# A change to a kernel

A Trainium2 kernel in Tile. Each change is traced through the code before it is run; then its result is given, and at the end why.

## The inputs

From the reference program:

~~~python
D_MODEL = 1024
BATCH = 1
SEQ = 256
DEPTH = 2
HEAD_DIM = 64
BRANCH_WIDTH = 512
N_BRANCH = 4
SSM_HEADS = 8
SSM_HEAD_DIM = 64
SSM_INNER = SSM_HEADS * SSM_HEAD_DIM
SSM_GROUPS = 2
SSM_STATE = 128
SSM_CONV = 4
SSM_CHUNK = 256
SSM_CONV_CH = SSM_INNER + 2 * SSM_GROUPS * SSM_STATE
FOX_HEADS = 8
MOBA_HEADS = 8
MOBA_BLOCK = 256
MOBA_TOPK = 3
MOBA_Q_BLOCK = 64
DSA_HEADS = 8
IDX_HEADS = 4
IDX_DIM = 64
DSA_TOPK = 256
Q_BLOCK = 128
ROPE_THETA = 10000.0
FFN_HIDDEN = -(-8 * D_MODEL // (3 * 256)) * 256
EPS = 1e-6
IN_SPLITS = (
    SSM_INNER, SSM_INNER, SSM_GROUPS * SSM_STATE, SSM_GROUPS * SSM_STATE, SSM_HEADS,
    FOX_HEADS * HEAD_DIM, FOX_HEADS * HEAD_DIM, FOX_HEADS * HEAD_DIM, FOX_HEADS,
    MOBA_HEADS * HEAD_DIM, MOBA_HEADS * HEAD_DIM, MOBA_HEADS * HEAD_DIM,
    DSA_HEADS * HEAD_DIM, DSA_HEADS * HEAD_DIM, DSA_HEADS * HEAD_DIM,
    IDX_HEADS * IDX_DIM, IDX_DIM, IDX_HEADS,
)
D_IN = sum(IN_SPLITS)
CTX_LEN = 256
GRID_W = 64
A_HEADS = 4
def setup_inputs(seed=0):
    out = dict(first_inputs(seed))
    for name, value in second_inputs(seed + 1).items():
        if name != "x":
            out[name + "_2"] = value
    return out
def setup_inputs(seed=0):
    import zlib
    import numpy as np
    out = dict(_drawn_inputs(seed))
    spreads = {}
    factors = {'b_gate': 4.639,
     'norm1_g_2': 3.804,
     'ln_v_g_2': 6.679,
     'ln_v_b_2': 8.0,
     'b_s_2': 8.0,
     'q_norm_g_2': 8.0,
     'k_norm_g_2': 8.0,
     'lam_q1_2': 3.173,
     'lam_k1_2': 197.168,
     'lam_q2_2': 6.094,
     'lam_k2_2': 189.168,
     'subln_g_2': 5.692,
     'conv_b_2': 8.0,
     'ln_c_g_2': 8.0,
     'ln_c_b_2': 37.693,
     'ffn_conv_b_2': 8.0,
     'norm2_g_2': 3.944}
    for name, (base, spread) in spreads.items():
        noise = np.random.default_rng([zlib.crc32(name.encode()), seed]).standard_normal(out[name].shape)
        drawn = base * np.exp(spread * noise) if base else spread * noise
        out[name] = jnp.asarray(drawn.astype(out[name].dtype))
    for name, factor in factors.items():
        out[name] = (out[name] * factor).astype(out[name].dtype)
    return out
~~~

## The kernel

This version passes the check below. Parts that the changes do not touch are left out, as marked.

~~~python
import math
from contextlib import ExitStack, contextmanager
import numpy as np
import concourse.bass as bass
import concourse.tile as tile
from concourse import mybir
F32 = mybir.dt.float32
FR = mybir.dt.float32r
AF = mybir.ActivationFunctionType
ALU = mybir.AluOpType
AX = mybir.AxisListType
PSUM = bass.MemoryType.PSUM
D = 1024
T = 256
HID = 2816
NH = HID // 128
# ... lines 17 to 22 left out
UNIT = 1024
# ... lines 24 to 32 left out
def n_units(key, w, cols, kt, per):
    out = []
    for k0 in range(0, kt, per):
        out.append((key + (k0,), w, k0, min(per, kt - k0), cols))
    return out
def first_units(l):
# ... lines 39 to 41 left out
    for nm, c in (("dq", C_DQ), ("dk", C_DK), ("dv", C_DV), ("mq", C_MQ), ("mk", C_MK), ("mv", C_MV)):
        u += n_units((nm,), w, rng(c, 512), 8, 2)
    for nm, c in (("fq", C_FQ), ("fk", C_FK)):
        u += [((nm, m), w, 0, 8, rng(c + 128 * m, 128)) for m in range(4)]
# ... lines 46 to 53 left out
    u += n_units(("cvv",), ("w_in_2", 0), rng(B_VV, 512), 8, 2) if l else n_units(("ck",), ("w_in_2", 0), rng(B_K, 512), 8, 2)
    for m in range(NH):
        u.append((("g", m), ("w_ffn_in", l), 0, 8, rng(128 * m, 128)))
        u.append((("up", m), ("w_ffn_in", l), 0, 8, rng(HID + 128 * m, 128)))
    for s in range(2):
        u += n_units(("fo", s), ("w_ffn_out", l), rng(512 * s, 512), NH, 2)
    if l == 0:
        u += n_units(("cq",), ("w_in_2", 0), rng(B_Q, 512), 8, 2)
    return u
def second_units(l):
    w = ("w_in_2", l)
    u = []
    for m in range(2):
        u.append((("ca", m), w, 0, 8, rng(B_CA + 128 * m, 128)))
        u.append((("cg", m), w, 0, 8, rng(B_CG + 128 * m, 128)))
    for nm, c in (("k", B_K), ("q", B_Q), ("vv", B_VV)):
        u += n_units((nm,), w, rng(c, 512), 8, 2)
    u += n_units(("v",), w, rng(B_V, 256), 8, 4)
    u += [(("u", m), w, 0, 8, rng(B_U + 128 * m, 128)) for m in range(2)]
    for s, k0 in wo_order(l):
        u.append((("wo", s, k0), ("w_out_2", l), k0, 2, rng(512 * s, 512)))
    for part in ffn_parts(l):
        for m in part:
            u.append((("g", m), ("w_gate_2", l), 0, 8, rng(128 * m, 128)))
            u.append((("up", m), ("w_val_2", l), 0, 8, rng(128 * m, 128)))
        for s in range(2):
            for k0 in range(part[0], part[-1] + 1, 2):
                u.append((("fo", s, k0), ("w_down_2", l), k0, min(2, part[-1] + 1 - k0), rng(512 * s, 512)))
    return u
def wo_order(l):
    late = [(s, k) for s in range(2) for k in (2, 4)]
    early = [(s, k) for s in range(2) for k in (0, 6)]
    return early + late if l else early[:2] + late[:2] + early[2:] + late[2:]
def ffn_parts(l):
    return (range(0, 11), range(11, 22)) if l == 0 else (range(0, NH),)
def unit_size(u):
    return u[3] * len(u[4])
class Pack:
# ... lines 92 to 95 left out
    def add(self, name, width, fn):
        self.at[name] = (self.n, width)
        self.items.append((name, fn))
# ... lines 99 to 102 left out
    def fill(self, inp):
        out = np.empty((128, self.n), np.float32)
        for name, fn in self.items:
            o, w = self.at[name]
            out[:, o:o + w] = fn(inp)
# ... lines 108 to 124 left out
def second_params(l):
# ... lines 126 to 132 left out
    for nm in ("lam_q1", "lam_k1", "lam_q2", "lam_k2"):
        p.add(nm, 64, lambda i, nm=nm: bc(i[nm + "_2"][l]))
# ... lines 135 to 139 left out
    p.add("fconv_w", 66, lambda i: i["ffn_conv_w_2"][l].reshape(3, NH, 128).transpose(2, 1, 0).reshape(128, 66))
    p.add("fconv_b", NH, lambda i: cols_of(i["ffn_conv_b_2"][l]))
# ... lines 142 to 177 left out
class Stream:
    def __init__(self, k, layers, ahead=3):
        self.k = k
        self.units = []
        for dram, units in layers:
            o = 0
            for u in units:
                self.units.append((u[0], unit_size(u), dram, o))
# ... lines 186 to 189 left out
    def _load(self):
        i = self.loaded
        _, n, dram, o = self.units[i]
# ... lines 193 to 196 left out
    def _split(self):
        i = self.split
        while self.loaded < len(self.units) and self.loaded <= i + 2:
# ... lines 200 to 202 left out
        hi = self.k.wp.tile([128, UNIT], FR, tag="hi", name=f"hi_{i}", bufs=self.k.HL)
        lo = self.k.wp.tile([128, UNIT], FR, tag="lo", name=f"lo_{i}", bufs=self.k.HL)
        with self.k.behind(self.k.SB):
            nc.scalar.activation(hi[:, :n], raw[:, :n], AF.Copy)
        eng = nc.gpsimd if self.k.lo_pool and i % self.k.lo_pool == 0 else nc.vector
        with self.k.behind(self.k.SB):
            eng.tensor_sub(lo[:, :n], raw[:, :n], hi[:, :n].bitcast(F32))
        self.parts[i] = (hi, lo)
        self.split += 1
    def pre(self, n=None):
        goal = min(len(self.units), self.used + (self.ahead if n is None else n))
        while self.split < goal:
            self._split()
    def next(self, key, hold=False):
        i = self.used
        assert self.units[i][0] == key, (self.units[i][0], key)
        self.pre(1)
        if not hold:
            self.pre()
        self.used += 1
        return self.parts.pop(i)
class Kern:
    RAW = 5
    GAP = 0
    MPOOL = (1,)
    BRF = 0
    WOSIDE = 2
# ... lines 230 to 235 stand in the diff
    SIDE2 = 5
    WM_AHEAD = 2
    HL = 3
    NSLOT = 20
    TMP = {256: 7, 576: 2, 512: 8}
    def __init__(self, nc, tc, ctx, dr, stop=None):
        self.nc, self.tc, self.dr = nc, tc, dr
        self.stop = stop
        e = ctx.enter_context
        self.cp = e(tc.tile_pool(name="const", bufs=1))
        self.wp = e(tc.tile_pool(name="wts", bufs=4))
        self.sp = e(tc.tile_pool(name="slots", bufs=self.NSLOT))
        self.tp = e(tc.tile_pool(name="tmp", bufs=3))
        self.mp = e(tc.tile_pool(name="psmm", bufs=4, space=PSUM))
        self.ap = e(tc.tile_pool(name="psax", bufs=4, space=PSUM))
        self.dp = e(tc.tile_pool(name="scratch", bufs=1, space=bass.MemoryType.DRAM))
        self.x = self.cp.tile([128, 2, D], F32, name="x")
        self.xc = self.cp.tile([128, 2, D], F32, name="xc")
        self.ident = self.cp.tile([128, 128], F32, name="ident")
        for h in range(2):
            for t in range(2):
                sl = slice(512 * h, 512 * h + 512)
                nc.sync.dma_start(self.x[:, t, sl], dr["x"][128 * t:128 * t + 128, sl])
        nc.sync.dma_start(self.ident, dr["ident"])
        self.ones = self.cp.tile([128, 1], F32, name="ones")
        nc.gpsimd.memset(self.ones, 1.0)
        self.nh = self.cp.tile([128, 1], F32, name="neghalf")
        nc.gpsimd.memset(self.nh, -0.5)
        self.par = {}
        self.uid = 0
# ... lines 266 to 272 stand in the diff
    @contextmanager
    def behind(self, on=True):
        with ExitStack() as es:
            for i in self.front if on else ():
                es.enter_context(self.tc.issue_after(i))
            yield
    def nm(self, s):
        self.uid += 1
        return f"{s}_{self.uid}"
    def slot(self, name, dtype=F32):
        return self.sp.tile([128, 1024], dtype, tag="s", name=self.nm(name))
    def tmp(self, name, n, dtype=F32, bufs=3):
        size = 512 if n == 384 else n
        return self.tp.tile([128, n], dtype, tag=f"t{size}", name=self.nm(name), bufs=self.TMP[size])
    def junk(self):
        return self.tp.tile([128, 512], mybir.dt.bfloat16, tag="t256", name=self.nm("junk"), bufs=self.TMP[256])
    def small(self, name, n, bufs=4):
        return self.tp.tile([128, n], F32, tag=f"m_{name}", name=self.nm(name), bufs=bufs)
    def mm_ps(self):
        return self.mp.tile([128, 512], F32, tag="mm", name=self.nm("mm"))
    def ax_ps(self):
        return self.ap.tile([128, 512], F32, tag="ax", name=self.nm("ax"))
    def row(self, name, l):
        t = self.tp.tile([128, D], F32, tag="row", name=self.nm("row"), bufs=2)
        self.nc.sync.dma_start(t, self.dr["rows"][ROW_AT[(name, l)]:ROW_AT[(name, l)] + 1, :].to_broadcast([128, D]))
        return t
    def params(self, which, l):
        p = first_params(l) if which == "f" else second_params(l)
        t = self.tp.tile([128, p.n], F32, tag="par" + which, name=self.nm("par"), bufs=1)
# ... lines 302 to 307 left out
    def split_ps(self, src, hi, lo, scale=None):
        nc = self.nc
        if scale is None:
            nc.scalar.activation(hi, src, AF.Copy)
            nc.vector.tensor_sub(lo, src, hi.bitcast(F32))
        else:
            nc.scalar.activation(hi, src, AF.Copy, scale=scale)
            nc.vector.scalar_tensor_tensor(lo, src, scale, hi.bitcast(F32), op0=ALU.mult, op1=ALU.subtract)
# ... lines 316 to 322 left out
    def norm_acts(self, ntok):
        per = 1024 // ntok
        out = []
        for _ in range(8 // per):
            hi, lo = self.slot("hThi", FR), self.slot("hTlo", FR)
            for k in range(per):
                o = slice(ntok * k, ntok * k + ntok)
                out.append((hi[:, o], lo[:, o]))
        return out
    def norm_T(self, x, q4, acts, tok0, gain, shift=None):
        with self.tc.high_priority(offset=self.HP if tok0 == 0 else self.GHP[1]):
            self.norm_T_body(x, q4, acts, tok0, gain, shift)
    def norm_T_body(self, x, q4, acts, tok0, gain, shift):
        nc = self.nc
        rs = self.inv_rms(q4)
        dg = self.tmp("dg", 256)
        nc.vector.tensor_mul(dg.rearrange("p (t c) -> p t c", t=2), self.ident[:, None, :].to_broadcast([128, 2, 128]),
                             rs[:, :, None].to_broadcast([128, 2, 128]))
        for kp in range(4):
# ... lines 342 to 347 left out
            for kk in range(2):
                k = 2 * kp + kk
                src = ps[:, 256 * kk:256 * kk + 256]
                hi, lo = (a[:, tok0:tok0 + 256] for a in acts[k])
                g = gain[:, k:k + 1]
                if shift is None:
                    a = nc.scalar.activation(hi, src, AF.Copy, scale=g)
                    b = nc.vector.scalar_tensor_tensor(lo, src, g, hi.bitcast(F32), op0=ALU.mult, op1=ALU.subtract)
                else:
                    v = self.tmp("nv", 256)
                    a = nc.scalar.activation(v, src, AF.Identity, scale=g, bias=shift[:, k:k + 1])
                    nc.vector.tensor_copy(hi, v)
                    b = nc.vector.tensor_sub(lo, v, hi.bitcast(F32))
                if k == self.FRONT:
                    self.front = [a.ins, b.ins]
    def run_side(self, n=1):
        for lane in self.lanes:
            for _ in range(n):
                while lane:
                    try:
                        next(lane[0])
                        break
                    except StopIteration:
                        lane.pop(0)
    def drain_side(self):
        while any(self.lanes):
            self.run_side()
    def finish(self, gen):
        while any(gen in lane for lane in self.lanes):
            self.run_side()
    def fill(self, n):
        for _ in range(n):
            self.filled += 1
            with self.behind():
                if self.filler is not None and next(self.filler, "end") == "end":
# ... lines 383 to 389 left out
    def proj_T(self, key, ps, acts, nk=8, width=128, m=0, part=None):
        hi, lo = self.st.next(key) if part is None else part
        for k in range(nk):
            o = k * width + 128 * m
            self.mm3(ps, (hi[:, o:o + 128], lo[:, o:o + 128]), acts[k], k == 0, k == nk - 1)
    def proj_T_held(self, keys, pss, acts, order):
        parts = [self.st.next(key, hold=True) for key in keys]
        for g in order:
            o = slice(256 * g, 256 * g + 256)
            sub = [(a[:, o], b[:, o]) for a, b in acts]
            for part, ps in zip(parts, pss):
                self.proj_T(None, ps[:, o], sub, part=part)
    def proj_N(self, key, acts, width, k0=0, per=2, side=1, kbs=None, ps=None, last=True, held=0):
        nt = acts[0][0].shape[-1] // 128
        first = ps is None
        ps = ps or [self.mm_ps() for _ in range(nt)]
        nk = len(acts)
        kbs = list(kbs or range(0, nk, per))
        def some(part, kb, ts):
            hi, lo = part
            for t in ts:
                tt = slice(128 * t, 128 * t + 128)
                for k in range(kb, min(nk, kb + per)):
                    o = (k - kb) * width
                    ah, al = acts[k]
                    self.mm3(ps[t][:, :width], (ah[:, tt], al[:, tt]), (hi[:, o:o + width], lo[:, o:o + width]),
                             first and k == kbs[0], last and k == min(nk, kbs[-1] + per) - 1)
        for kb in kbs[:len(kbs) - held]:
            some(self.st.next(key + (k0 + kb,)), kb, range(nt))
            self.run_side(side)
        if held:
            parts = [(self.st.next(key + (k0 + kb,), hold=True), kb) for kb in kbs[-held:]]
            for t in range(0, nt, nt // 2):
                for part, kb in parts:
                    some(part, kb, range(t, t + nt // 2))
        return ps
    def rope_nat(self, ps, dst, heads, cos, sin, halves):
        nc = self.nc
        w = heads * 64
        a = self.tmp("ra", 512)
# ... lines 430 to 433 left out
        b = self.tmp("rb", 512)
# ... lines 435 to 455 left out
    def post_norm(self, x, key, acts, gain):
# ... lines 457 to 459 left out
        for s in range(2):
            sl = slice(512 * s, 512 * s + 512)
            ps = self.proj_N(key(s), acts, 512)
# ... lines 463 to 466 left out
            for t in range(2):
                yg[s, t] = self.tmp("yg", 512)
                nc.vector.tensor_mul(yg[s, t], ps[t], gain[:, sl])
        self.fill(self.GAP)
        for s, t in ((0, 0), (0, 1), (1, 0), (1, 1)):
          with self.tc.high_priority(offset=self.HP):
            sl = slice(512 * s, 512 * s + 512)
# ... lines 474 to 486 left out
    def first_layer(self, x, x4, l, done=None):
        nc = self.nc
        P = self.params("f", l)
        hT = self.norm_acts(256)
        self.norm_T(x, x4, hT, 0, P["norm_mix_pre"])
        if done is not None:
# ... lines 493 to 503 left out
        causal = self.cst["causal"]
        rope = self.cst["rope"].rearrange("p (n t d) -> p n t d", n=4, t=2)
        hb = self.small("hb", 32, bufs=2)
        nc.vector.tensor_scalar(hb, P["b_gate"], 0.5, None, op0=ALU.mult)
        lane = self.lanes[0]
        ps = self.proj_N(("idx",), hT, 340, per=3)
        inat, wi, v16 = [], [], self.small("v16", 32, bufs=2)
        for t in range(2):
            n = self.tmp("inat", 384, bufs=2)
            self.rope_nat(ps[t], n[:, :320], 5, rope[:, 0, t], rope[:, 1, t], 1)
            nc.gpsimd.tensor_copy(n[:, 320:384], n[:, 256:320])
            w = self.small("wi", 4)
            nc.vector.tensor_scalar(w, ps[t][:, 320:324], 0.5, None, op0=ALU.mult)
            nc.vector.tensor_add(v16[:, 16 * t:16 * t + 16], ps[t][:, 324:340], P["dtff_b"])
            inat.append(n)
            wi.append(w)
        sel = self.small("sel", 384, bufs=1)
        g_idx = self.dsa_index(inat, wi, sel)
# ... lines 522 to 527 stand in the diff
            for t in range(2):
                nc.scalar.activation(v[:, 512 * t:512 * t + 512], ps[t], AF.Copy)
            return v
        def roped(key, scaled):
            ps = self.proj_N((key,), hT, 512)
            nat = self.slot(key + "n")
            for t in range(2):
                self.rope_nat(ps[t], nat[:, 512 * t:512 * t + 512], 8, rope[:, 2 * scaled, t], rope[:, 2 * scaled + 1, t], 1)
            return [nat[:, :512], nat[:, 512:]]
        def direct(key, scale):
            o = self.slot(key)
            for m in range(0, 4, 2):
                ps = self.mm_ps()
                for j in range(2):
                    self.proj_T((key, m + j), ps[:, 256 * j:256 * j + 256], hT)
                    self.run_side()
                nc.scalar.activation(o[:, 256 * m:256 * m + 512], ps, AF.Copy, scale=scale)
            return o
        ys = {}
        for n, (a, b, c) in ((3, ("dq", "dk", "dv")), (2, ("mq", "mk", "mv"))):
            qn = roped(a, 1)
            kn = roped(b, 0)
            qT, kT = self.slot(a), self.slot(b)
            self.transpose_to(qn, qT, 4)
            v = natural(c)
            self.transpose_to(kn, kT, 4)
            if n == 3:
                self.finish(g_idx)
            y = self.slot("y")
            m = sel if n == 3 else causal
            g = self.causal_attn(qT, kT, v, lambda h, m=m: (m[:, :128], [(m[:, 128:384],)]), y)
            lane.append(g)
            ys[n] = (y, g)
        qT = direct("fq", -0.125)
        kT = direct("fk", 1.0)
        v = natural("fv")
        self.finish(g_small)
        y = self.slot("y")
        g = self.fox(qT, kT, v, y)
        lane.append(g)
        ys[1] = (y, g)
        xbc = [self.slot("xbc") for _ in range(2)]
        for m in range(8):
# ... lines 571 to 573 left out
            self.proj_T(("xbc", m), u, hT)
# ... lines 575 to 581 left out
            self.run_side()
        zt = self.slot("z")
        for m in range(4):
            if m % 2 == 0:
                ps = self.mm_ps()
            self.proj_T(("z", m), ps[:, 256 * (m % 2):256 * (m % 2) + 256], hT)
            if m % 2:
                th = self.tmp("ra", 512)
                nc.scalar.activation(th, ps, AF.Tanh, scale=0.5)
                nc.vector.scalar_tensor_tensor(zt[:, 256 * (m - 1):256 * (m + 1)], th, 1.0, ps, op0=ALU.add, op1=ALU.mult)
            self.run_side()
        y = self.slot("y")
        g = self.ssm(P, xbc, zt, y)
        lane.append(g)
        ys[0] = (y, g)
        mg = [self.slot("mg") for _ in range(2)]
        for n in (3, 2, 1, 0):
            y, g = ys.pop(n)
            gt = [self.slot("gt") for _ in range(2)]
            for m in range(8):
# ... lines 602 to 604 left out
                self.proj_T(("gate", n, m), p, hT)
                nc.scalar.activation(gt[m // 4][:, 256 * (m % 4):256 * (m % 4) + 256], p, AF.Tanh, scale=0.5,
                                     bias=hb[:, 8 * n + m:8 * n + m + 1])
                self.run_side(2)
                if l == 0 and m % 2:
                    self.fill(1)
                if m == 6:
                    self.finish(g)
                    yh, yl = self.slot("yh", FR), self.slot("yl", FR)
                    for i in range(2):
                        o = slice(512 * i, 512 * i + 512)
                        self.split_ps(y[:, o], yh[:, o], yl[:, o])
            acts = [(yh[:, 256 * k:256 * k + 256], yl[:, 256 * k:256 * k + 256]) for k in range(4)]
            for m in range(4):
                ps = self.mm_ps()
                part = self.st.next(("br", n, m))
                for j in range(2):
                    self.proj_T(None, ps[:, 256 * j:256 * j + 256], acts, nk=4, width=256, m=j, part=part)
                o = slice(512 * (m % 2), 512 * (m % 2) + 512)
# ... lines 624 to 626 left out
                else:
                    t2 = self.tmp("ra", 512)
                    nc.vector.scalar_tensor_tensor(t2, gg, 1.0, ps, op0=ALU.add, op1=ALU.mult)
                    nc.gpsimd.tensor_add(dst, dst, t2)
                self.run_side(2)
                self.fill(self.BRF)
        self.drain_side()
        acts = []
        for i in range(2):
            hi, lo = self.slot("mh", FR), self.slot("ml", FR)
            for j in range(2):
                o = slice(512 * j, 512 * j + 512)
                self.split_ps(mg[i][:, o], hi[:, o], lo[:, o], 0.5)
            acts += [(hi[:, 256 * k:256 * k + 256], lo[:, 256 * k:256 * k + 256]) for k in range(4)]
        self.ctx_norm(256)
        x4 = self.post_norm(x, lambda s: ("wo", s), acts, g_post)
        done = self.ctx_proj(("ck", "cvv")[l])
        if self.stop == ("f", l, "mix"):
            return x4, done
        hT = self.norm_acts(256)
# ... lines 647 to 659 stand in the diff
        done = {}
        if ntok == 512 and part[0] == 0:
            done = {("g", 0): self.mm_ps(), ("up", 0): self.mm_ps(), ("g", 1): self.mm_ps()}
            self.proj_T_held(list(done), list(done.values()), hT, (0, 1))
        for i, m in enumerate(part):
            if i % per == 0:
                hi, lo = self.slot("hh", FR), self.slot("hl", FR)
            pg = done.get(("g", m)) or self.mm_ps()
            pu = done.get(("up", m)) or (pg[:, 256:] if ntok == 256 else self.mm_ps())
            pg = pg[:, :ntok]
            if ("g", m) not in done:
                self.proj_T(("g", m), pg, hT)
            if ("up", m) not in done:
                self.proj_T(("up", m), pu, hT)
# ... lines 674 to 680 stand in the diff
        nc = self.nc
        gh, th, tt = self.tmp("gh", 256), self.tmp("th", 256), self.tmp("tt", 256)
        nc.scalar.activation(gh, pg, AF.Copy, scale=0.5)
        nc.scalar.activation(th, pg, AF.Tanh, scale=0.5)
        nc.vector.scalar_tensor_tensor(tt, th, 1.0, pu, op0=ALU.add, op1=ALU.mult)
        self.hid_split(tt, gh, hi, lo)
    def hid_split(self, tt, gh, hi, lo):
        nc = self.nc
        nc.gpsimd.tensor_mul(tt, tt, gh)
        nc.scalar.activation(hi, tt, AF.Copy)
        nc.gpsimd.tensor_sub(lo, tt, hi.bitcast(F32))
    def dsa_index(self, inat, wi, sel):
        nc = self.nc
        qk = self.slot("iqk")
        self.transpose_to([inat[0], inat[1]], qk, 3)
        yield
        work = []
        for t in range(2):
            w = 128 * (t + 1)
            rl = self.slot("rl")
# ... lines 701 to 708 left out
            acc = self.tmp("isc", 256)
# ... lines 710 to 716 left out
            work.append(acc[:, :w])
# ... lines 718 to 724 left out
        for t, o in ((0, slice(0, 128)), (1, slice(128, 384))):
# ... lines 726 to 728 left out
    def causal_attn(self, qT, kT, v, mask, y):
        nc = self.nc
        pe = {}
        def score(h):
            i, p0 = h // 2, 64 * (h % 2)
            ps = self.ax_ps()
            q = qT[p0:p0 + 64, 256 * i:256 * i + 256]
            k = kT[p0:p0 + 64, 256 * i:256 * i + 256]
            nc.tensor.matmul(ps[:, 0:128], q[:, :128], k[:, :128], start=True, stop=True)
            nc.tensor.matmul(ps[:, 128:384], q[:, 128:], k, start=True, stop=True)
            sm = self.tmp("sm", 384)
# ... lines 740 to 752 left out
            p = self.tmp("p", 384)
            for t, o in ((0, slice(0, 128)), (1, slice(128, 384))):
                nc.scalar.activation(p[:, o], sm[:, o], AF.Exp, scale=-1.0, bias=mx[:, t:t + 1], accum_out=sums[:, t:t + 1])
            nc.vector.reciprocal(rc, sums)
            for t, o in ((0, slice(0, 128)), (1, slice(128, 384))):
                nc.vector.tensor_scalar(p[:, o], p[:, o], rc[:, t:t + 1], None, op0=ALU.mult)
            pe[h] = p
        def trans(h):
# ... lines 761 to 765 left out
            pt = self.tmp("pt", 384, bufs=4)
            nc.scalar.activation(pt, ps[:, :384], AF.Copy)
            pe[h] = pt
        def pv(i):
# ... lines 770 to 781 left out
            o = slice(256 * i, 256 * i + 256)
# ... lines 783 to 794 left out
    def small_scan(self, P, v16):
        nc = self.nc
        n = 32
        s = lambda nm: self.small(nm, n, bufs=1)
# ... lines 799 to 815 left out
        self.dt8 = self.cp.tile([128, 16], F32, tag="dt8", name=self.nm("dt8"), bufs=2)
        vals = self.cp.tile([128, 32], F32, tag="vals", name=self.nm("vals"), bufs=2)
# ... lines 818 to 830 left out
        cs = self.tmp("cs", 256)[:16, :]
        nc.vector.tensor_copy(cs, ps[:16, :256])
        csd = self.dp.tile([16, 256], F32, tag="csd", name=self.nm("csd"), bufs=2)
# ... lines 834 to 839 left out
        self.nacs = self.cp.tile([128, 32], F32, tag="nacs", name=self.nm("nacs"), bufs=2)
        nc.vector.tensor_scalar(self.nacs, ps[:, :32], -1.0, None, op0=ALU.mult)
        yield
    def bcast_cs(self, r0):
        nc = self.nc
        out = []
        for half in range(2):
            b = self.slot("bc")
# ... lines 848 to 850 left out
            out.append(b)
        return out
    def diag(self, bcs, sign, fill):
        nc = self.nc
        out = []
        for b in bcs:
            d = self.slot("dg")
# ... lines 858 to 861 left out
            out.append(d)
        return out
    def fox(self, qT, kT, v, y):
# ... lines 865 to 871 left out
        yield from self.causal_attn(qT, kT, v, mask, y)
    def ssm(self, P, xbc, zt, ysb):
# ... lines 874 to 877 left out
        for i in range(2):
            th = self.slot("th")
# ... lines 880 to 885 left out
        xdt = self.slot("xdt")
# ... lines 887 to 894 left out
        for g in range(2):
# ... lines 896 to 911 left out
            for i in range(2):
# ... lines 913 to 921 left out
                o = slice(256 * m, 256 * m + 256)
# ... lines 923 to 925 left out
        sq = self.slot("sq")
# ... lines 927 to 940 left out
        for m in range(4):
            o = slice(256 * m, 256 * m + 256)
# ... lines 943 to 946 left out
    def mods(self, l):
# ... lines 948 to 957 left out
        md = self.dp.tile([2, 2, D], F32, tag="md", name=self.nm("md"), bufs=2)
# ... lines 959 to 961 left out
        def load():
            r, h, k = units[len(loaded)]
            wm = self.wp.tile([128, UNIT], F32, tag="raw", name=f"wm{l}_{r}_{h}_{k}", bufs=self.RAW)
            nc.sync.dma_start(wm, dr["w_mod"][l, r, h, k // 2])
            loaded.append(wm)
        for i, (r, h, k0) in enumerate(units):
            nw = 2 if l == 0 or r < 2 else 1
            while len(loaded) <= min(47, i + self.WM_AHEAD):
                load()
            if h == 0 and k0 == 0:
                col = self.cp.tile([128, 2, 8], F32, tag=f"mcol{r}", name=self.nm("mcol"), bufs=2)
                self.mcol[l, r] = col
            if k0 == 0:
                acc = self.tp.tile([128, 1024], F32, tag="macc", name=self.nm("macc"), bufs=1)
# ... lines 976 to 990 left out
            for which in range(nw):
# ... lines 992 to 994 left out
                o = slice(4 * h, 4 * h + 4)
# ... lines 996 to 1000 left out
    def mod_row(self, l, which, i):
        t = self.tp.tile([128, D], F32, tag="row", name=self.nm("mrow"), bufs=2)
# ... lines 1003 to 1008 left out
    def second_setup(self, l):
        nc = self.nc
        P = self.params("s", l)
        self.P2 = P
        ax = self.cst["axial"].rearrange("p (n t d) -> p n t d", n=2, t=2)
        for nm, sc in (("q", -0.125), ("k", 1.0)):
            g = P[nm + "_norm_g"]
            gs = self.small(nm + "g", 64, bufs=1)
            nc.vector.tensor_scalar(gs, g, sc, None, op0=ALU.mult)
            P[nm + "gs"] = gs
            tabs = self.tp.tile([128, 256], F32, tag=nm + "tab", name=self.nm("tab"), bufs=1)
# ... lines 1020 to 1027 left out
            P[nm + "tab"] = t4
# ... lines 1029 to 1049 left out
    def head_norm(self, P, nm, g, p):
# ... lines 1051 to 1054 left out
        sq, ss = self.tmp("ra", 512), self.small("ss", 8)
        nc.scalar.activation(sq, p, AF.Square)
        n = self.tmp("xn", 512)
        n3 = n.rearrange("p (h d) -> p h d", d=64)
        if g == 0:
            self.rope_nat(p, n, 8, P[nm + "tab"][:, 0, t], P[nm + "tab"][:, 1, t], 2)
        else:
            nc.vector.tensor_mul(n3, p.rearrange("p (h d) -> p h d", d=64),
                                 P[nm + "gs"][:, None, :].to_broadcast([128, 8, 64]))
# ... lines 1064 to 1067 left out
    def qk_heads(self, P, nm, acts, dsts):
        ps = self.proj_N((nm,), acts, 512)
        for g, dst in enumerate(dsts):
            nat = [self.head_norm(P, nm, g, ps[2 * g + t] if g else (ps[t], t)) for t in range(2)]
            self.late.append(lambda nat=nat, dst=dst: self.transpose_to(nat, dst, 4))
    def run_late(self):
        for f in self.late:
            f()
        self.late = []
    def gelu2(self, dst, ps):
        nc = self.nc
        n = ps.shape[-1]
        sq = self.tmp("gsq", n)
# ... lines 1081 to 1084 left out
    def diff_attn(self, P, qT, keys, acts, goal):
# ... lines 1086 to 1088 left out
        def score(h, t):
            pr = []
            sums, rc = self.small("sums", 2), self.small("rc", 2)
            for m in range(2):
                ps = self.ax_ps()
                for j, (kT, _) in enumerate(keys):
                    nc.tensor.matmul(ps[:, 256 * j:256 * j + 256],
                                     qT[64 * m:64 * m + 64, 256 * h + 128 * t:256 * h + 128 * t + 128],
                                     kT[64 * m:64 * m + 64, 256 * h:256 * h + 256], start=True, stop=True)
                mx = self.small("mx1", 1, bufs=6)
                nc.vector.tensor_reduce(mx, ps[:, :W], axis=AX.X, op=ALU.min)
                p = self.tmp("dp", 512, bufs=4)
                nc.scalar.activation(p[:, :W], ps[:, :W], AF.Exp, scale=-1.0, bias=mx, accum_out=sums[:, m:m + 1])
                pr.append(p)
# ... lines 1103 to 1107 left out
        def trans(a):
# ... lines 1109 to 1111 left out
            at = self.tmp("at", 512)
# ... lines 1113 to 1117 left out
                v = keys[k // 2][1]
                nc.tensor.matmul(po[:, 128 * h:128 * h + 128], at[:, 128 * k:128 * k + 128],
                                 v[:, 512 * (k % 2) + 128 * h:512 * (k % 2) + 128 * h + 128], start=k == 0, stop=k == n - 1)
        def sumsq(po, h, s4):
            sq = self.tmp("osq", 256)
            o = slice(128 * h, 128 * h + 128)
            nc.vector.tensor_scalar(sq[:, :128], po[:, o], LIM, -LIM, op0=ALU.min, op1=ALU.max)
            nc.scalar.activation(sq[:, 128:], sq[:, :128], AF.Square, scale=1.0 / 32, accum_out=s4[:, h:h + 1])
        def subln(po, s4):
            on, r4 = self.tmp("on", 512), self.small("or4", 4)
            nc.vector.tensor_scalar(r4, s4, OVER, EPS / 8, op0=ALU.min, op1=ALU.add)
            nc.gpsimd.tensor_tensor(r4, r4, self.nh.to_broadcast([128, 4]), op=ALU.pow)
            nc.vector.scalar_tensor_tensor(r4, s4, OVER, r4, op0=ALU.is_lt, op1=ALU.mult)
            nc.vector.tensor_mul(on.rearrange("p (h d) -> p h d", d=128), po.rearrange("p (h d) -> p h d", d=128),
                                 r4[:, :, None].to_broadcast([128, 4, 128]))
            return on
        def finish(on, t):
            ps = self.ax_ps()
# ... lines 1136 to 1149 stand in the diff
                if ph == 0:
                    po, s4 = self.ax_ps(), self.small("os4", 4)
                at = trans(pa)
                yield
                pv(po, ph, at)
                sumsq(po, ph, s4)
                if ph == 3:
                    late = (subln(po, s4), pt)
                yield
            if late is not None and h == 1:
                finish(*late)
                late = None
            if t is not None:
                prev = (t, h, a)
        if goal:
            self.tails.append(None)
# ... lines 1166 to 1177 stand in the diff
        j = self.tmp("lj", 256)
        nc.scalar.activation(j, src, AF.Copy, accum_out=sm[:, 0:1])
        nc.vector.tensor_scalar(sm[:, 0:1], sm[:, 0:1], -1.0 / 256, None, op0=ALU.mult)
        nc.scalar.activation(dst, src, AF.Identity, bias=sm[:, 0:1])
        nc.scalar.activation(j, dst, AF.Square, accum_out=sm[:, 1:2])
        self.rstd(rs, sm[:, 1:2], 1.0 / 256, eps)
        return rs
    def gmlp(self, P, acts, out):
        nc = self.nc
        ntok = acts[0][0].shape[-1]
        nt = ntok // 128
        ps = self.proj_N(("v",), acts, 256, per=4, side=self.SIDE2)
        vb = []
        for t in range(nt):
            z, v = self.tmp("gz", 256), self.tmp("gv", 256)
            self.gelu2(z, ps[t][:, :256])
            rs = self.layer_norm(z, v, 4.0 * EPS)
            nc.vector.scalar_tensor_tensor(v, v, rs, P["ln_v_g"], op0=ALU.mult, op1=ALU.mult)
            nc.vector.tensor_add(v, v, P["ln_v_b"])
            vb.append(v)
        us = []
        for m in range(2):
            pu = self.mm_ps()
            u = self.tmp("gu", 512)
            self.proj_T(("u", m), pu[:, :ntok], acts)
            self.gelu2(u[:, :ntok], pu[:, :ntok])
            us.append(u)
            self.run_side(self.SIDE2)
        for i in range(2):
# ... lines 1207 to 1212 left out
            ga = self.tmp("ga", 512)
# ... lines 1214 to 1216 left out
            self.split_ps(ga[:, :ntok], *out[i], scale=0.5)
    def conformer(self, P, acts, out):
        nc = self.nc
        ng = acts[0][0].shape[-1] // 256
# ... lines 1221 to 1223 left out
        if ng == 2:
            done = {("ca", 0): self.mm_ps(), ("cg", 0): self.mm_ps(), ("ca", 1): self.mm_ps()}
            self.proj_T_held(list(done), list(done.values()), acts, (1, 0))
        def proj(key):
            ps = done.get(key)
            if ps is None:
                ps = self.mm_ps()
                self.proj_T(key, ps[:, :w], acts)
                self.run_side()
            return ps
        for m in range(2):
            pa, pg = proj(("ca", m)), proj(("cg", m))
            yp, th = self.tmp("yp", 576), self.tmp("cth", 512)
            nc.gpsimd.memset(yp, 0.0)
            nc.scalar.activation(th[:, :w], pg[:, :w], AF.Tanh, scale=0.5)
            y3 = yp.rearrange("p (g c) -> p g c", g=2)
            nc.vector.scalar_tensor_tensor(y3[:, :ng, 15:271], th[:, :w].rearrange("p (g c) -> p g c", g=ng), 1.0,
                                           pa[:, :w].rearrange("p (g c) -> p g c", g=ng), op0=ALU.add, op1=ALU.mult)
            cv = self.tmp("cv", 512)
            cvs.append(cv)
            g = self.conv_taps(P, m, y3[:, :ng], cv[:, :w].rearrange("p (g c) -> p g c", g=ng))
            gens.append(g)
            self.lanes[1 + m].append(g)
        tail = self.conformer_tail(P, gens, cvs, ng, out)
        self.lanes[3].append(tail)
        return tail
    def conv_taps(self, P, m, y, c):
        nc, hw = self.nc, P["hconv"]
        nc.scalar.activation(c, y[:, :, 0:256], AF.Identity, scale=hw[:, 31 * m:31 * m + 1], bias=P["conv_b"][:, m:m + 1])
        ng = y.shape[1]
# ... lines 1254 to 1266 stand in the diff
        while any(g in lane for g in gens for lane in self.lanes):
            yield
        for g in range(ng):
            ps = self.ax_ps()
            for t in range(2):
                for m in range(2):
                    nc.tensor.transpose(ps[:, 256 * t + 128 * m:256 * t + 128 * m + 128],
                                        cvs[m][:, 256 * g + 128 * t:256 * g + 128 * t + 128], self.ident)
            cn = self.tmp("cn", 512)
            for t in range(2):
                c = cn[:, 256 * t:256 * t + 256]
                rs = self.layer_norm(ps[:, 256 * t:256 * t + 256], c)
                nc.vector.tensor_scalar(c, c, rs, None, op0=ALU.mult)
            yield
            ps = self.ax_ps()
            for m in range(2):
                for t in range(2):
# ... lines 1284 to 1286 left out
            for m in range(2):
# ... lines 1288 to 1290 left out
                th = self.tmp("cth", 256)
                nc.scalar.activation(th, c, AF.Tanh, scale=0.5)
                nc.vector.scalar_tensor_tensor(c, th, 1.0, c, op0=ALU.add, op1=ALU.mult)
                hi, lo = (a[:, 256 * g:256 * g + 256] for a in out[6 + m])
                self.split_ps(c, hi, lo, scale=0.5)
            yield
    def convffn_unit(self, P):
        nc = self.nc
        def fn(m, pg, pu, hi, lo):
            w, b = P["hfw"], P["hfb"]
            n = pg.shape[-1]
            gh, th = self.tmp("gh", n), self.tmp("th", n)
# ... lines 1303 to 1308 left out
            self.hid_split(th, gh, hi, lo)
        return fn
    def gated_add(self, xs, key, acts, gates, k0=0, sums=True, out=None, pss=None):
        nc = self.nc
        x4 = [self.small("x4", 4) for _ in xs] if sums else None
        for s in range(2):
            sl = slice(512 * s, 512 * s + 512)
            ps = self.proj_N(key(s), acts, 512, k0=k0, held=self.HELD if s and sums else 0) if pss is None else pss(s)
            for g, x in enumerate(xs):
                for t in range(2):
                  with self.tc.high_priority(offset=self.GHP[g]):
                    y = self.tmp("xn", 512)
# ... lines 1321 to 1324 left out
                    if out is not None:
                        nc.sync.dma_start(out[128 * t:128 * t + 128, sl], x[:, t, sl])
        return x4
    def ctx_norm(self, ntok):
        if self.P2 is None:
# ... lines 1330 to 1332 left out
        gain, shift = self.mod_cols(0, 1, 0, self.P2["norm1_g"])
        self.norm_T(self.xc, self.xc4, self.ctx_acts, ntok - 256, gain, shift)
    def ctx_proj(self, key):
        nc = self.nc
        ps = self.proj_N((key,), self.ctx_acts, 512)
        d = self.dp.tile([128, 1024], F32, tag=key, name=self.nm(key), bufs=1)
        self.ctx_out[key] = d
        def keep(i, fn):
            o = self.tmp("keep", 512)
            fn(o)
            nc.gpsimd.dma_start(d[:, 512 * i:512 * i + 512], o)
        def done():
            if key == "cvv":
                for t in range(2):
                    keep(t, lambda o, t=t: nc.scalar.activation(o, ps[t], AF.Copy))
            else:
                nat = [self.head_norm(self.P2, key[1:], 1, ps[t]) for t in range(2)]
                def later():
                    for i in range(2):
# ... lines 1352 to 1357 stand in the diff
        return t
    def second_layer(self, xs, x4, l, out=None):
        P = self.P2 if l == 0 else self.second_setup(l)
        ng = 2 if l == 0 else 1
        ntok = 256 * ng
        if l == 0:
            hT = hkv = self.ctx_acts
            todo = (0,)
        else:
            hkv = self.norm_acts(512)
            hT = [(a[:, :256], b[:, :256]) for a, b in hkv]
            todo = (0, 1)
        for g in todo:
            gain, shift = self.mod_cols(l, g, 0, P["norm1_g"])
            self.norm_T(xs[g], x4[g], hkv, 256 * g, gain, shift)
        per = 1024 // ntok
        yhl = [(self.slot("yh", FR), self.slot("yl", FR)) for _ in range(8 // per)]
# ... lines 1375 to 1388 stand in the diff
        n = 1 if l == 0 else 2
        for i in range(n):
            kT[i], v[i] = self.slot("k"), self.slot("vv")
        qT[0] = self.slot("q")
        lat = [(a[:, :256], b[:, :256]) for a, b in hT]
# ... lines 1394 to 1402 stand in the diff
            self.nc.scalar.activation(v[i // 2][:, 512 * (i % 2):512 * (i % 2) + 512], ps[i], AF.Copy)
        self.v_ready = True
        self.gmlp(P, hT, acts)
        self.lo_pool = 0
        self.finish(cg)
        pss = [None, None]
        def wo(i):
            s, k = wo_order(l)[i]
            n = sum(1 for a, _ in wo_order(l)[:i] if a == s)
            pss[s] = self.proj_N(("wo", s), acts, 512, kbs=(k,), ps=pss[s], last=n == 3, side=self.WOSIDE)
        early = 4 if l else 2
        while len(self.tails) < 1:
            self.run_side()
        for i in range(early):
            wo(i)
        self.tails.append(None)
        self.drain_side()
        done = [early]
        def slab(s):
            if s and not l:
                wo(done[0])
                return self.proj_N(("wo", 1), acts, 512, kbs=[k for _, k in wo_order(l)[5:]], ps=pss[1], held=3)
            while done[0] < 8 and (s == 1 or done[0] < (6 if l else 4)):
# ... lines 1426 to 1429 left out
        x4 = self.gated_add(xs[:ng], None, acts, gates, pss=slab)
        if self.stop is not None and self.stop == ("s", l, self.stop[2], "mix"):
            return x4
        hT = self.norm_acts(ntok)
        for g in range(ng):
            gain, shift = self.mod_cols(l, g, 1, P["norm2_g"])
            self.norm_T(xs[g], x4[g], hT, 256 * g, gain, shift)
        gates = [self.mod_row(l, g, 1) for g in range(ng)]
        parts = ffn_parts(l)
        for part in parts:
            hid = self.ffn_in(hT, part, self.convffn_unit(P))
            x4 = self.gated_add(xs[:ng], lambda s: ("fo", s), hid, gates, k0=part[0], sums=part is parts[-1] and l == 0, out=out)
        return x4
    def build(self, out):
# ... lines 1444 to 1454 left out
        for l in range(2):
            x4, done = self.first_layer(x, x4, l, done)
            if stop is not None and stop[:2] == ("f", l):
                return dump(x)
        x4 = [x4, None]
        for l in range(2):
            while self.filled < 48 * (l + 1):
                self.fill(1)
            x4 = self.second_layer([x, xc], x4, l, out if l == 1 and stop is None else None)
def pack_stream(inp, units):
# ... lines 1465 to 1467 left out
    for _, w, k0, nk, cols in units:
# ... lines 1469 to 1509 left out
~~~

## The check

Each version is built for the chip and then run in the instruction-level simulator with its race detector on. The run must end, and the outputs must be finite and agree with the reference within bounds. A version can fail by a data race, a semaphore race, a deadlock, NaN or inf, wrong values, a read of memory that it has not written, or a refusal by the build. The simulator fills memory that was never written with NaN and refuses most reads of bytes that still belong to an earlier tile. Tile gives a tile its slot at its first write; tiles of one tag take their slots in the order in which the code first writes them, while other ready work may be reordered; a deadlock over slots is found when the kernel is built. The race detector takes semaphore waits and drains, with what follows from them, as order. Queue order serves between TensorE's matmuls and transposes, except in the row-tile case below; on another engine it does not order a compute instruction's write after an earlier compute instruction's read, whatever the distance. It also counts as data races, when nothing orders them, two engines on one PSUM bank and 32-partition quadrant, reads included; two matmuls from different row tiles of one tiling mode into one bank and quadrant; and two Pool instructions in which different Q7 cores both read or both write the same 16 partitions, the cores being counted from each operand's start partition. A wait on an engine's compute instruction covers its earlier compute instructions. Most reads of SBUF or PSUM bytes last written under another tensor's name are refused, padding included.

## Change 1, to the kernel above

~~~diff
--- before.py
+++ after.py
@@ -230,6 +230,8 @@
     POOL_TAPS = 15
     HP = 300
     HELD = 3
+    KEEP = False
+    TSTEP = 3
     SB = False
     FRONT = 7
     GHP = (300, 0)
@@ -266,7 +268,7 @@
         self.lanes = [[] for _ in range(5)]
         self.lo_pool = 0
         self.front = []
-        self.P2, self.late, self.ctx_out = None, [], {}
+        self.P2, self.late, self.ctx_out, self.tails = None, [], {}, []
         self.filler, self.filled = None, 0
         layers = [(dr[f"w_f{l}"], first_units(l)) for l in range(2)] + [(dr[f"w_s{l}"], second_units(l)) for l in range(2)]
         self.st = Stream(self, layers)
@@ -522,6 +524,7 @@
         lane.append(g_idx)
         g_small = self.small_scan(P, v16)
         lane.append(g_small)
+        self.run_late()
         def natural(key):
             ps = self.proj_N((key,), hT, 512)
             v = self.slot(key)
@@ -647,13 +650,16 @@
         self.norm_T(x, x4, hT, 0, P["norm_ffn_pre"])
         with self.behind():
             done()
-        hid = self.ffn_in(hT, range(NH), self.swiglu_unit)
+        if l:
+            self.lanes[0].append(self.ctx_attn())
+        hid = self.ffn_in(hT, range(NH), self.swiglu_unit, side=2 if l else 1)
         self.run_late()
+        self.drain_side()
         if l:
             self.ctx_norm(512)
         x4 = self.post_norm(x, lambda s: ("fo", s), hid, g_fpost)
         return x4, None if l else self.ctx_proj("cq")
-    def ffn_in(self, hT, part, fn):
+    def ffn_in(self, hT, part, fn, side=1):
         ntok = hT[0][0].shape[-1]
         per = 1024 // ntok
         hid, hi, lo = [], None, None
@@ -674,7 +680,7 @@
             o = slice(ntok * (i % per), ntok * (i % per) + ntok)
             fn(m, pg, pu, hi[:, o], lo[:, o])
             hid.append((hi[:, o], lo[:, o]))
-            self.run_side()
+            self.run_side(side)
             self.fill(ntok // 256)
         return hid
     def swiglu_unit(self, m, pg, pu, hi, lo):
@@ -1136,14 +1142,18 @@
             for h in range(4):
                 nc.tensor.transpose(ps[:, 128 * h:128 * h + 128], on[:, 128 * h:128 * h + 128], self.ident)
             nc.scalar.activation(yo[t], ps, AF.Copy, scale=P["sg"])
-        yo = [self.tmp("yo", 512) for _ in range(2)]
+        if acts is None:
+            y = self.slot("yo")
+            yo = [y[:, :512], y[:, 512:]]
+        else:
+            yo = [self.tmp("yo", 512) for _ in range(2)]
         units = [(t, h) for t in range(2) for h in range(4)]
         po, prev, late = None, None, None
         for t, h in units + [(None, None)]:
             if t is not None:
                 a = score(h, t)
                 yield
-            while not self.v_ready:
+            while goal and not self.v_ready:
                 yield
             if prev is not None:
                 pt, ph, pa = prev
@@ -1166,12 +1176,17 @@
         while len(self.tails) < goal:
             yield
         finish(*late)
+        if acts is None:
+            self.spill("cy", y)
+            return
         for h in range(4):
             hi, lo = acts[2 + h]
-            for t in range(2):
-                o = slice(128 * t, 128 * t + 128)
-                self.split_ps(yo[t][:, 128 * h:128 * h + 128], hi[:, o], lo[:, o])
+            self.put_heads(yo, h, hi, lo)
         yield
+    def put_heads(self, yo, h, hi, lo):
+        for t in range(2):
+            o = slice(128 * t, 128 * t + 128)
+            self.split_ps(yo[t][:, 128 * h:128 * h + 128], hi[:, o], lo[:, o])
     def layer_norm(self, src, dst, eps=EPS):
         nc = self.nc
         sm, rs = self.small("lsum", 2), self.small("lrs", 1)
@@ -1254,13 +1269,15 @@
         for j in range(1, 31):
             wj = hw[:, 31 * m + j:31 * m + j + 1]
             if m == 0 or j > self.POOL_TAPS:
-                nc.vector.scalar_tensor_tensor(c, y[:, :, j:j + 256], wj, c, op0=ALU.mult, op1=ALU.add)
+                i = nc.vector.scalar_tensor_tensor(c, y[:, :, j:j + 256], wj, c, op0=ALU.mult, op1=ALU.add)
+                if self.KEEP:
+                    self.tc.keep_in_program_order(i)
             else:
                 t = self.tmp("tap", 256 * ng)
                 t3 = t.rearrange("p (g c) -> p g c", g=ng)
                 nc.scalar.activation(t3, y[:, :, j:j + 256], AF.Copy, scale=wj)
                 nc.gpsimd.tensor_add(c, c, t3)
-            if j % 3 == 0:
+            if j % self.TSTEP == 0:
                 yield
     def conformer_tail(self, P, gens, cvs, ng, out):
         nc = self.nc
@@ -1352,6 +1369,13 @@
                         keep(i, lambda o: self.transpose_to([n[:, 256 * i:256 * i + 256] for n in nat], o, 2))
                 self.late.append(later)
         return done
+    def spill(self, key, t):
+        d = self.dp.tile([128, 1024], F32, tag=key, name=self.nm(key), bufs=1)
+        self.ctx_out[key] = d
+        self.nc.gpsimd.dma_start(d, t)
+    def ctx_attn(self):
+        kT, qT, v = (self.ctx_load(k) for k in ("ck", "cq", "cvv"))
+        return self.diff_attn(self.P2, qT, [(kT, v)], None, 0)
     def ctx_load(self, key):
         t = self.slot(key)
         self.nc.sync.dma_start(t, self.ctx_out[key])
@@ -1375,14 +1399,9 @@
         acts = [tuple(y[:, ntok * (k % per):ntok * (k % per) + ntok] for y in yhl[k // per]) for k in range(8)]
         self.lo_pool = 3
         sub = lambda g: [tuple(a[:, 256 * g:256 * g + 256] for a in act) for act in acts]
-        self.v_ready = l == 0
+        self.v_ready = False
         self.tails = []
         kT, qT, v = ([None, None] for _ in range(3))
-        cattn = None
-        if l == 0:
-            kT[1], qT[1], v[1] = (self.ctx_load(k) for k in ("ck", "cq", "cvv"))
-            cattn = self.diff_attn(P, qT[1], [(kT[1], v[1])], sub(1), 0)
-            self.lanes[4].append(cattn)
         cg = self.conformer(P, hT, acts)
         if l == 0:
             hkv = [(a[:, :256], b[:, :256]) for a, b in hkv]
@@ -1394,9 +1413,10 @@
         self.qk_heads(P, "k", hkv, kT[:n])
         self.qk_heads(P, "q", lat, qT[:1])
         self.run_late()
-        if cattn is not None:
-            self.finish(cattn)
-        self.v_ready = False
+        if l == 0:
+            kT[1], v[1], y = (self.ctx_load(k) for k in ("ck", "cvv", "cy"))
+            for h in range(4):
+                self.put_heads([y[:, :512], y[:, 512:]], h, *sub(1)[2 + h])
         self.lanes[0].append(self.diff_attn(P, qT[0], [(kT[g], v[g]) for g in range(2)], sub(0), 2))
         ps = self.proj_N(("vv",), hkv, 512)
         for i in range(2 * n):
~~~

### Trace

1. The diff, in order.
 - Constants: `KEEP = False`, `TSTEP = 3`.
 - `__init__`: `self.tails` starts as `[]`.
 - `first_layer`: `self.run_late()` is added after `lane.append(g_small)`; it touches "keep" tiles (tag t512), ax banks and DRAM "cq".
 - FFN of `first_layer`: for l = 1 `self.ctx_attn()` goes on lane 0 and `side=2`; `drain_side()` follows `run_late()`.
 - `ffn_in`: `run_side(side)`.
 - `diff_attn`: with `acts is None`, the result goes to one slot (tag "s") and then to DRAM "cy"; the `v_ready` wait applies only when `goal` is nonzero; `put_heads` is factored out.
 - `conv_taps`: optional ordering call, and a named step.
 - New `spill` and `ctx_attn`.
 - `second_layer`: the context attention is removed; "ck", "cvv", "cy" are loaded after `run_late`, and `put_heads` fills `sub(1)`.

2. Constants and `conv_taps`. `KEEP` is False, so `keep_in_program_order` is never called. `j % self.TSTEP` equals the old `j % 3`. The local `i` shadows nothing used there.

3. Are "ck", "cq" and "cvv" all written in DRAM before `ctx_attn` traces its loads?
 - "ck": projected in layer 0, its `done()` appends `later`, and layer 0's `run_late()` after `ffn_in` stores both halves.
 - "cq": `ctx_proj("cq")` is returned by layer 0 and passed as `done` into layer 1. The call itself stands in left-out lines under `if done is not None:`; it precedes the new `run_late()`, which issues both `keep` stores. Previously that `later` ran only after layer 1's FFN, which would be too late for `ctx_attn`; the new line moves it.
 - "cvv": `with self.behind(): done()` stores at once, two `keep` calls covering columns 0..511 and 512..1023, one line before `self.ctx_attn()`.
 `ctx_attn` is an ordinary function, so its loads are traced at that point, after all six stores. The tiles are DRAM pool tiles, so the store-to-load waits come from dependency tracking.

4. The early `run_late` in layer 0 finds `self.late` empty. In layer 1, t512 (8 slots) then holds two `inat` and two "xn" tiles, plus at most two "keep": 6. The "xn" tiles are released far earlier than before, so pressure falls. `later` is called with `i` still current, since `keep` invokes `fn(o)` immediately.

5. Slots during layer 1's FFN, `NSLOT = 20`. `hT`: `norm_acts(256)`, per = 4, 2 pairs, 4 slots. `hid`: 22 units at 4 per pair, 6 pairs, 12 slots. Context q, k, v: 3. `y`: 1. The sum is 20. Does anything else stay alive? The 256-token `ctx_acts` (4 slots) is last read by the "cvv" projection, traced before `hT`; `mh`/`ml` end with "wo". In layer 0 `ctx_acts` lives on for "cq" (4+12+4 = 20), but no attention is added there. So 20 of 20: exact, and no holder waits on a later tile.

6. Next claimant: `ctx_norm(512)` writes a 512-token set, 4 pairs, 8 slots, with `hid` still holding 12. The `drain_side()` before it traces the attention to its end, so q, k, v and `y` (after the spill DMA) give 4, and `hT` gives 4. 12 + 8 = 20. Without that drain the generator would straddle the norm; the added line closes it.

7. `diff_attn` with `acts=None, goal=0`. First trip: (0,0) scores, yields; `goal and not self.v_ready` short-circuits, so the not yet created `v_ready` is not read; `prev` is None. Middle trip (1,0): handles `ph == 3`, sets `late` for t = 0. At (1,1), `h == 1`, `finish` writes `yo[0] = y[:, :512]`. Last trip (None, None): trans and pv for (1,3), `late` for t = 1. Then `len(self.tails) < 0` is false, `finish(*late)` writes `y[:, 512:]`, and `spill` reads 1024 fully written columns. `self.tails` is not touched, `goal` being 0.

8. PSUM in that phase. `swiglu_unit` works on "mm" tiles; the attention uses "ax" with 4 banks: two score tiles, `po`, and one for trans or finish. Do the score matmuls at partitions 0 and 64, two row tiles, share a bank? Each m takes its own `ax_ps()`, and live tiles do not share a bank. On reuse of a bank, the release waits on the earlier tile's readers on other engines, so the earlier writes are over. Evacuation is by ScalarE and VectorE only, as the Trainium skill's PSUM page demands; the only Pool compute printed in this path is the `pow` on SBUF `r4`.

9. Tmp tags there: `gh, th, tt` on t256 (7 slots) beside one `osq`, all short-lived; t512 holds at most three "dp", "at" and "on". `yo` no longer takes t512. SBUF gains no tag; only DRAM "cy" is new, allocated once.

10. `second_layer(0)` slots: `ctx_acts` 8, then "k", "q" 10, the loads kT[1], v[1], y 13, `put_heads` first writes pairs 1 and 2: 17. `y` ends: 16. "vv": 17. Conformer tail, pair 3: 19. `gmlp` writes pair 0 after the last "u" projection frees the 8 of `hT`. Fits.

11. Indices: `sub(1)[2 + h]` gives the columns 256..511 of act 2+h; `put_heads` writes 128t..128t+127 from `yo[t][:, 128h:...]`. The old body did the same on the same act tuples. `split_ps` reads SBUF on ScalarE and VectorE, legal for both.

12. The removed `finish(cattn)` also drove the conformer lanes for many rounds. Can a loop now starve or crowd t512? By "vv", lanes 1 and 2 have had about 9 and 8 rounds ("cg" 1, "k" 4, "q" 4); "vv" adds 4, which passes the 10 yields of `conv_taps`. The tail needs about five more, and the first `run_side(5)` calls in `gmlp`'s projection give ten. During them t512 holds cv 2, dp 3, at 1, cn 1 = 7 of 8. Before the "u" tiles appear the convolution tiles are gone, so lane 0 meets `gmlp` in the old state. `self.finish(cg)` still completes the tail.

13. `v_ready = False` at the start harms nothing: lane 0's generator (goal 2) is created later, and `self.v_ready = True` follows the V copies. `tails = []` is reset per call, one append by the generator and one by the caller reach 2.

14. Weighing: no fault followed from the printed lines. The riskiest access is the exact 20-slot fit in layer 1's FFN and the `ctx_norm(512)` after it; `self.drain_side()` closes it. The "cq" read is closed by the early `run_late()`. The residual risk is in left-out lines, such as the allocation of `ctx_acts`. The forecast is a pass.

Verdict before the run: it passes the check (chance of passing: 86 in 100).

### Result

The version passed the check.

## Why change 1 passed

A near version produced NaN or inf:

~~~text
NonfiniteError: cq_680_7003 has 131072 nan elements, 100%
~~~

From that version to this one:

~~~diff
--- before.py
+++ after.py
@@ -525,4 +525,5 @@
         g_small = self.small_scan(P, v16)
         lane.append(g_small)
+        self.run_late()
         def natural(key):
             ps = self.proj_N((key,), hT, 512)
~~~

`ctx_attn` loads "ck", "cq" and "cvv" just before layer 1's `ffn_in` is traced, so all three must have been stored in code order before that. "cvv" is stored inside `done()`. "ck" and "cq" are stored only when their `later` closure runs. For "ck" that is layer 0's `run_late()` after `ffn_in`. The closure of the "cq" projection is returned by layer 0 and called from left-out lines early in layer 1. Its `later` then waits in `self.late` until the added `self.run_late()`, which stands before `self.lanes[0].append(self.ctx_attn())`.

The near version differs by that line alone. There the next `run_late()` comes after `ffn_in`, so the load precedes both stores. 131072 is 128 × 1024, a whole "cq" tile, and all of it is NaN. The message does not say whether this is the DRAM tile or the loaded slot; either way nothing had been stored in "cq" when it was read. "ck" was already stored and is not reported.

The deciding rule comes from the code, the check's NaN fill and the message: dependency tracking orders a load only after stores traced before it; a store traced later cannot feed it. In the old kernel the load stood in `second_layer`, after every `run_late()` of `first_layer`.

On a chip. No chip run of this version is shown, and a pass in the simulator leaves that open.

The trace in hindsight. Step 3 decided it: the "cq" stores precede the load only through the new line.

Step 6 is false: "Without that drain the generator would straddle the norm". The context attention takes 1 + 7 × 3 + 2 = 24 yields, so it ends at the 25th call. `side=2` over 22 units gives 44, so it ends in the 13th unit, before the drain. Step 14 repeats the error in "`self.drain_side()` closes it". Its "exact 20-slot fit" in layer 1's FFN, taken from step 5's "20 of 20: exact", is also wrong: in code order 4 + 1 + 8 = 13 slots are held when the attention ends (of its own four only `y`), and 4 + 12 = 16 at the last unit.

Step 12's "needs about five more" holds: two of the tail's seven calls fall within "vv", leaving five.

The pass settles the slot doubts. Steps 3, 5 and 12 rested partly on left-out lines.

To carry over. When a load from DRAM scratch moves earlier, find where each deferred closure that stores those bytes is actually run, and check that every one is traced before the load.
